# A change to a kernel

A Trainium2 kernel in Tile. Each change is traced through the code before it is run; then its result is given, and at the end why.

## The inputs

From the reference program:

~~~python
D_MODEL = 1024
BATCH = 1
SEQ = 2048
DEPTH = 1
DEC_BATCH = 1
DEC_SEQ = 32
PAST_LEN = 512
CHUNK = 64
N_META = 16
H_ATT = 4
D_QK = 64
D_V = 2 * D_QK
W_ATT = H_ATT * D_V
W_CONV = D_MODEL - W_ATT
CONV_W = 3
N_SPLIT = 8
W_IN = W_ATT * 4 + W_CONV * 4
N_BUCKETS = 32
MAX_DIST = 128
Q_BLOCK = 128
EPS = 1e-6
NEG = -1e30
SCALE = D_QK ** -0.5
kernel_name = "hybrid_diffattn_shortconv_stream_step"
f32 = jnp.float32
_drawn_inputs = setup_inputs
def setup_inputs(seed: int = 0) -> dict:
    key = jax.random.key(seed)
    ks = jax.random.split(key, 17)
    nrm = jax.random.normal
    return {
        "x_prompt": nrm(ks[0], (BATCH, SEQ, D_MODEL), f32),
        "x_sample": nrm(ks[1], (DEC_BATCH, DEC_SEQ, D_MODEL), f32),
        "cache_k": nrm(ks[2], (DEPTH, DEC_BATCH, N_META + PAST_LEN, H_ATT, 2 * D_QK), f32),
        "cache_v": nrm(ks[3], (DEPTH, DEC_BATCH, N_META + PAST_LEN, H_ATT, D_V), f32),
        "state_conv": nrm(ks[4], (DEPTH, DEC_BATCH, CONV_W - 1, W_CONV), f32),
        "meta_tokens": nrm(ks[5], (N_META, D_MODEL), f32),
        "rel_bias": 0.1 * nrm(ks[6], (N_BUCKETS, H_ATT), f32),
        "norm_g": 1.0 + 0.1 * nrm(ks[7], (DEPTH, D_MODEL), f32),
        "w_in": nrm(ks[8], (DEPTH, D_MODEL, W_IN), f32) * D_MODEL ** -0.5,
        "conv_w": nrm(ks[9], (DEPTH, CONV_W, W_CONV), f32) * CONV_W ** -0.5,
        "lambda_q1": 0.1 * nrm(ks[10], (DEPTH, D_QK), f32),
        "lambda_k1": 0.1 * nrm(ks[11], (DEPTH, D_QK), f32),
        "lambda_q2": 0.1 * nrm(ks[12], (DEPTH, D_QK), f32),
        "lambda_k2": 0.1 * nrm(ks[13], (DEPTH, D_QK), f32),
        "subln_g": 1.0 + 0.1 * nrm(ks[14], (DEPTH, D_V), f32),
        "w_out": nrm(ks[15], (DEPTH, W_ATT + W_CONV, D_MODEL), f32) * (W_ATT + W_CONV) ** -0.5,
        "final_g": 1.0 + 0.1 * nrm(ks[16], (D_MODEL,), f32),
    }
def setup_inputs(seed=0):
    import zlib
    import numpy as np
    out = dict(_drawn_inputs(seed))
    spreads = {}
    factors = {'rel_bias': 3.55, 'lambda_q1': 200.0, 'lambda_q2': 64.0, 'lambda_k2': 33.224}
    for name, (base, spread) in spreads.items():
        noise = np.random.default_rng([zlib.crc32(name.encode()), seed]).standard_normal(out[name].shape)
        drawn = base * np.exp(spread * noise) if base else spread * noise
        out[name] = __import__('jax').numpy.asarray(drawn.astype(out[name].dtype))
    for name, factor in factors.items():
        out[name] = (out[name] * factor).astype(out[name].dtype)
    return out
~~~

## The kernel

This version passes the check below.

~~~python
import math
from contextlib import ExitStack
import numpy as np
import concourse.bass as bass
import concourse.tile as tile
from concourse import mybir
from concourse.masks import make_identity
from concourse._compat import with_exitstack
F32 = mybir.dt.float32
F32R = mybir.dt.float32r
AF = mybir.ActivationFunctionType
ALU = mybir.AluOpType
AX = mybir.AxisListType
P = 128
D = 1024
KT = D // P
SEQ = 2048
NS = 32
NM = 16
NX = NS + NM
PAST = 512
H = 4
NK = NM + SEQ
QT = 512
NQ = SEQ // QT
EPS = 1e-6
NEG = -1e30
BIG = 3e38
WIN = 256
LV = WIN + P - 1
NP = (12, 6)
XB = 6
CQ, CK, CV, CZ, CB, CC, CU, CG = range(0, 32, 4)
def rel_bucket(rel):
    n = np.abs(rel)
    nf = np.maximum(n, 1).astype(np.float32)
    large = 8 + (np.log(nf / np.float32(8)) / np.float32(math.log(16.0)) * np.float32(8)).astype(np.int32)
    return np.where(rel > 0, 16, 0) + np.where(n < 8, n, np.minimum(large, 15))
@with_exitstack
def hybrid_step(ctx: ExitStack, tc: tile.TileContext, x, xT, ckT, cv, scT, rel_bias, norm_g, w_in,
                conv_w, lam_in, subln_g, w_out, final_g, ohd,
                y_p, y_s, kT_p, v_p, cT_p, kT_s, v_s, cT_s):
    nc = tc.nc
    pool = lambda name, bufs, **kw: ctx.enter_context(tc.tile_pool(name=name, bufs=bufs, **kw))
    const = pool("const", 1)
    xp = pool("xp", 1)
    wp = pool("wp", 2)
    kv = pool("kv", 1)
    pp = pool("pp", 1)
    gp = pool("gp", 8)
    rp = pool("rp", 5)
    op = pool("op", 3)
    ap = pool("ap", 2)
    sm = pool("sm", 3)
    one = pool("one", 1)
    dram = pool("dram", 1, space=bass.MemoryType.DRAM)
    ps_j = pool("ps_j", 2, space=bass.MemoryType.PSUM)
    ps_s = pool("ps_s", 3, space=bass.MemoryType.PSUM)
    ps_t = pool("ps_t", 2, space=bass.MemoryType.PSUM)
    ps_o = pool("ps_o", 1, space=bass.MemoryType.PSUM)
    V, S, G, T = nc.vector, nc.scalar, nc.gpsimd, nc.tensor
    S.preload_act_table_set("natural_log_exp_and_others")
    f32 = lambda a: a.bitcast(F32) if a.dtype == F32R else a
    dma = lambda out, in_: nc.sync.dma_start(f32(out), f32(in_))
    g_tile = lambda n=564: gp.tile([P, 564], F32, tag="g", name="g")[:, :n]
    o_tile = lambda n=QT: op.tile([P, QT], F32, tag="o", name="o")[:, :n]
    r_tile = lambda n=560: rp.tile([P, 560], F32R, tag="r", name="r")[:, :n]
    ident = const.tile([P, P], F32, name="ident")
    make_identity(nc, ident)
    ones = const.tile([P, P], F32, name="ones")
    V.memset(ones, 1.0)
    ones_r = const.tile([P, P], F32R, name="ones_r")
    V.tensor_copy(ones_r, ones)
    ng = const.tile([P, KT], F32, name="ng")
    dma(ng, norm_g.rearrange("o (k p) -> p (o k)", p=P))
    cw = const.tile([P, 3, 4], F32, name="cw")
    g2 = const.tile([P, 1], F32, name="g2")
    hist = const.tile([P, 4, 2], F32, name="hist")
    V.memset(hist, 0.0)
    scs = const.tile([P, 4, 2], F32, name="scs")
    am = [const.tile([96, 256], F32R, name=f"am{i}", tag=f"am{i}") for i in range(2)]
    ms = [const.tile([96, P], F32R, name=f"ms{i}", tag=f"ms{i}") for i in range(H)]
    for t_ in am + ms:
        V.memset(f32(t_), 0.0)
    xh, xl = {}, {}
    rbs = {}
    def x_stats(p):
        ssq = sm.tile([P, 8], F32, tag="ssq", name="ssq", bufs=1)
        for j in range(8):
            xr = one.tile([P, QT], F32, tag="xt", name="xr", bufs=XB)
            r0 = NX + QT * p + P * (j // 2)
            dma(xr, x[r0:r0 + P, 512 * (j % 2):512 * (j % 2) + 512])
            S.activation(xr, xr, AF.Square, accum_out=ssq[:, j:j + 1])
        ssp, var, r, w = (sm.tile([P, 4], F32, tag=f"x{i}", name=f"x{i}", bufs=1) for i in range(4))
        V.tensor_reduce(ssp, ssq.rearrange("p (t i) -> p t i", i=2), op=ALU.add, axis=AX.X)
        rsqrt(r, ssp, var, w, 1.0 / D)
        return r
    def x_rms(p, r):
        rb = one.tile([P, NX + QT], F32, tag="rb", name="rb")
        pb = ps_j.tile([P, 512], F32, tag="pj", name="pb")
        dg = one.tile([P, QT], F32, tag="xt", name="dg", bufs=XB)
        with tc.high_priority():
            V.tensor_tensor(by_tile(dg), ident.unsqueeze(1).broadcast_to([P, 4, P]),
                            r.unsqueeze(2).broadcast_to([P, 4, P]), op=ALU.mult)
            T.matmul(pb, lhsT=ones, rhs=dg, start=True, stop=True)
            S.copy(rb[:, :QT], pb)
        rbs[p] = rb
    sqt = lambda n: rp.tile([P, 560], F32, tag="r", name="sq")[:, :n]
    def x_load(p):
        c0 = 0 if p == 0 else NX + QT * p
        tw = NX + QT if p == 0 else QT
        if p == 0:
            acc = [None, None]
        for k in range(KT):
            xt = g_tile(tw) if p == 0 else one.tile([P, QT], F32, tag="xt", name="xt", bufs=XB)
            dma(xt, xT[P * k:P * (k + 1), c0:c0 + tw])
            xh[k] = xp.tile([P, NX + QT], F32R, tag=f"xh{k}", name=f"xh{k}")
            xl[k] = xp.tile([P, NX + QT], F32R, tag=f"xl{k}", name=f"xl{k}")
            with tc.high_priority():
                S.activation(xh[k][:, :tw], xt, AF.Copy, scale=ng[:, k:k + 1])
                V.scalar_tensor_tensor(xl[k][:, :tw], xt, ng[:, k:k + 1], f32(xh[k][:, :tw]),
                                       op0=ALU.mult, op1=ALU.subtract)
            if p == 0:
                i = (1, 0, 1, 0, 1, 0, 0, 0)[k]
                sq = sqt(tw)
                (G.tensor_tensor(sq, xt, xt, op=ALU.mult) if i else S.activation(sq, xt, AF.Square))
                if acc[i] is None:
                    acc[i] = sq
                else:
                    (G if i else V).tensor_tensor(acc[i], acc[i], sq, op=ALU.add)
        if p == 0:
            rb = one.tile([P, NX + QT], F32, tag="rb", name="rb")
            for i in range(2):
                c = slice(280 * i, 280 * (i + 1))
                var, w = (pp.tile([P, 512], F32, tag="p1", name="xv", bufs=NP[1])[:, :280] for _ in range(2))
                ps = ps_t.tile([P, 2, 256], F32, tag="pt", name="pss").rearrange("p a b -> p (a b)")[:, :280]
                parts = [a[:, c] for a in acc if a is not None]
                for j, a in enumerate(parts):
                    T.matmul(ps, lhsT=ones, rhs=a, start=(j == 0), stop=(j == len(parts) - 1))
                with tc.high_priority():
                    rsqrt(rb[:, c], ps, var, w, 1.0 / D)
            rbs[0] = rb
    def rsqrt(r, ssum, var, w, scale):
        V.tensor_scalar(var, ssum, scale, EPS, op0=ALU.mult, op1=ALU.add)
        S.activation(r, var, AF.Ln)
        S.activation(r, r, AF.Exp, scale=-0.5)
        V.tensor_tensor(w, r, r, op=ALU.mult)
        V.tensor_tensor(w, w, var, op=ALU.mult)
        V.tensor_scalar(w, w, -0.5, 1.5, op0=ALU.mult, op1=ALU.add)
        V.tensor_tensor(r, r, w, op=ALU.mult)
    def softplus_neg(out, z):
        V.tensor_scalar(out, z, -1.0, 40.0, op0=ALU.mult, op1=ALU.min)
        S.activation(out, out, AF.Exp)
        S.activation(out, out, AF.Ln, bias=1.0)
        V.scalar_tensor_tensor(out, z, -1.0, out, op0=ALU.mult, op1=ALU.max)
    pre = {}
    def w_load(col, p):
        wr = wp.tile([P, KT, P], F32, tag="wraw", name="wr")
        dma(wr, w_in[col])
        w2 = []
        for i in range(2):
            wh = wp.tile([P, KT // 2, P], F32R, tag="wh", name="wh", bufs=4)
            wl = wp.tile([P, KT // 2, P], F32R, tag="wl", name="wl", bufs=4)
            wi = wr[:, KT // 2 * i:KT // 2 * (i + 1)]
            S.copy(wh, wi)
            (V if (col in (CK, CV) if p == 0 else col in (CQ, CZ)) else G).tensor_tensor(wl, wi, f32(wh), op=ALU.subtract)
            w2.append((wh, wl))
        return w2
    def proj(col, p, evac):
        w2 = pre.pop((col, p), None) or w_load(col, p)
        if p > 0:
            blks = [(0, QT)]
        elif col < CK or CZ <= col < CC or col >= CG:
            blks = [(NM, 288), (288, 560)]
        else:
            blks = [(0, 280), (280, 560)]
        for b0, b1 in blks:
            if p == 0 and col == CV:
                ps = ps_s.tile([P, 512], F32, tag="s", name="pj")[:, :b1 - b0]
            else:
                ps = ps_j.tile([P, 512], F32, tag="pj", name="pj")[:, :b1 - b0]
            for k in range(KT):
                wh, wl = w2[k // 4]
                for i, (a, b) in enumerate(((wh, xh), (wh, xl), (wl, xh))):
                    T.matmul(ps, lhsT=a[:, k % 4], rhs=b[k][:, b0:b1],
                             start=(k == 0 and i == 0), stop=(k == KT - 1 and i == 2))
            evac(ps, b0, b1)
    ksd = [dram.tile([2, P, NK], F32, name=f"ksd{h}", tag=f"ksd{h}") for h in range(H)]
    vd = [dram.tile([2, P, 16, P], F32, name=f"vd{h}", tag=f"vd{h}") for h in range(H)]
    cat = [dram.tile([P, 4, KT, P], F32, name=f"cat{p}", tag=f"cat{p}") for p in range(NQ)]
    cat_s = dram.tile([P, KT, NS], F32, name="cat_s")
    by_tile = lambda a: a.rearrange("p (t c) -> p t c", c=P)
    sig_l = {}
    def unit_a(h, p):
        tw = NX + QT if p == 0 else QT
        f0 = NM if p == 0 else 0
        smp = slice(tw - NS, tw)
        k0 = 0 if p == 0 else NM + QT * p
        kn = f0 + QT
        st = {}
        k32, kh, kl = g_tile(tw), r_tile(tw), r_tile(tw)
        def ev_k(ps, b0, b1):
            V.tensor_tensor(k32[:, b0:b1], ps, rbs[p][:, b0:b1], op=ALU.mult)
            S.copy(kh[:, b0:b1], k32[:, b0:b1])
            G.tensor_tensor(kl[:, b0:b1], k32[:, b0:b1], f32(kh[:, b0:b1]), op=ALU.subtract)
        proj(CK + h, p, ev_k)
        dma(kT_p[h, :, k0:k0 + kn], k32[:, :kn])
        ks = [kv.tile([P, NK], F32R, tag=f"ks{c}", name=f"ks{c}") for c in range(2)]
        for c in range(2):
            for i, src in enumerate((kh, kl)):
                if p > 0:
                    dma(ks[c][64 * i:64 * i + 64, :k0], ksd[h][i, 64 * c:64 * c + 64, :k0])
                dma(ks[c][64 * i:64 * i + 64, k0:k0 + kn], src[64 * c:64 * c + 64, :kn])
        if p < NQ - 1:
            for i, src in enumerate((kh, kl)):
                dma(ksd[h][i, :, k0:k0 + kn], src[:, :kn])
        st["ks"] = ks
        if p == 0:
            dma(kT_s[h], k32[:, smp])
            kts = one.tile([P, PAST], F32, tag="xt", name="kts", bufs=XB)
            dma(kts, ckT[h, :, :PAST])
            ktn = one.tile([P, NX], F32, tag="ktn", name="ktn")
            dma(ktn[:, :NM], ckT[h, :, PAST:])
            V.tensor_copy(ktn[:, NM:], k32[:, smp])
            st["kts"] = kts, ktn
        v32t = g_tile(tw)
        def ev_v(ps, b0, b1):
            V.tensor_tensor(v32t[:, b0:b1], ps, rbs[p][:, b0:b1], op=ALU.mult)
        proj(CV + h, p, ev_v)
        vh = kv.tile([P, 16, P], F32R, tag="vh", name="vh")
        vl = kv.tile([P, 16, P], F32R, tag="vl", name="vl")
        if p > 0:
            dma(vh[:, :4 * p], vd[h][0, :, :4 * p])
            dma(vl[:, :4 * p], vd[h][1, :, :4 * p])
        new = slice(4 * p, 4 * p + 4)
        ptp, ptg = (ps_s, "s") if p == 0 else (ps_j, "pj")
        pt = ptp.tile([P, 512], F32, tag=ptg, name="ptv").rearrange("p (j d) -> p j d", d=P)
        for j in range(4):
            T.transpose(pt[:, j], v32t[:, f0 + P * j:f0 + P * (j + 1)], ident)
        v32 = one.tile([P, QT], F32, tag="xt", name="v32", bufs=XB) if p == 3 else g_tile(512)
        v32 = v32.rearrange("p (j d) -> p j d", d=P)
        S.copy(v32, pt)
        V.tensor_copy(vh[:, new], v32)
        G.tensor_tensor(vl[:, new], v32, f32(vh[:, new]), op=ALU.subtract)
        r0 = NM + QT * p
        dma(v_p[r0:r0 + QT, h].rearrange("(j q) d -> q j d", q=P), v32)
        if p < NQ - 1:
            dma(vd[h][0, :, new], vh[:, new])
            dma(vd[h][1, :, new], vl[:, new])
        if p == 0:
            pe = ptp.tile([P, 512], F32, tag=ptg, name="pte")
            pm = pe[:NM, P:2 * P]
            T.transpose(pe[:NS, :P], v32t[:, smp], ident)
            T.transpose(pm, v32t[:, :NM], ident)
            ve = one.tile([NX, P], F32, tag="ve", name="ve")
            S.copy(ve[:NS], pe[:NS, :P])
            S.copy(ve[NS:], pm)
            dma(v_s[:, h], ve[:NS])
            dma(v_p[:NM, h], ve[NS:NX])
            m = ms[h]
            S.copy(m[32:48], pm)
            S.copy(m[0:16], pm)
            V.tensor_tensor(m[64:80], pm, f32(m[32:48]), op=ALU.subtract)
            cvt = one.tile([P, 4, P], F32, tag="xt", name="cvt", bufs=XB)
            dma(cvt, cv[:PAST, h].rearrange("(j q) d -> q j d", q=P))
            cvn = one.tile([NX, P], F32, tag="cvn", name="cvn")
            dma(cvn[:NM], cv[PAST:PAST + NM, h])
            dma(cvn[NM:NX], ve[:NS])
            st["cvt"] = [cvt[:, j] for j in range(4)] + [cvn]
        st["v"] = (vh, vl)
        qh, ql, q32 = r_tile(tw), r_tile(tw), g_tile(tw)
        qs = None
        if p == 0:
            qs = one.tile([P, 2 * NS], F32, tag="qs", name="qs")
            G.memset(qs, 0.0)
        def ev_q(ps, b0, b1):
            V.scalar_tensor_tensor(q32[:, b0:b1], ps, -0.125, rbs[p][:, b0:b1], op0=ALU.mult, op1=ALU.mult)
            S.copy(qh[:, b0:b1], q32[:, b0:b1])
            G.tensor_tensor(ql[:, b0:b1], q32[:, b0:b1], f32(qh[:, b0:b1]), op=ALU.subtract)
            if p == 0 and b1 == tw:
                for c in range(2):
                    V.tensor_copy(qs[64 * c:64 * c + 64, NS * c:NS * (c + 1)], q32[64 * c:64 * c + 64, smp])
        proj(CQ + h, p, ev_q)
        qd = []
        for c in range(2):
            pair = []
            for i, src in enumerate((qh, ql)):
                q2 = one.tile([P, QT], F32R, tag=f"q{c}{i}", name=f"q{c}{i}")
                for half in range(2):
                    dma(q2[64 * half:64 * half + 64], src[64 * c:64 * c + 64, f0:f0 + QT])
                pair.append(q2)
            qd.append(pair)
        st["q"] = qd
        st["qs"] = qs
        z32, l1 = g_tile(tw), g_tile(tw)
        def ev_z(ps, b0, b1):
            V.tensor_tensor(z32[:, b0:b1], ps, rbs[p][:, b0:b1], op=ALU.mult)
            softplus_neg(l1[:, b0:b1], z32[:, b0:b1])
        proj(CZ + h, p, ev_z)
        st["z"] = (z32, l1)
        return st
    def coefs(nm, l, nch, pn, lam=None):
        n = nm.shape[1]
        lam = lam2 if lam is None else lam
        cf = sm.tile([P, 2, 5], F32, tag="cf", name="cf")[:pn, :n, :nch]
        r = sm.tile([P, 2], F32, tag="r2", name="r2")[:pn, :n]
        if nch == 1:
            V.reciprocal(cf, l)
            V.tensor_tensor(cf, cf, lam[:pn].unsqueeze(2), op=ALU.mult)
            return cf
        M = sm.tile([P, 2], F32, tag="M2", name="M2")[:pn, :n]
        V.tensor_reduce(M, nm, op=ALU.min, axis=AX.X)
        V.tensor_tensor(nm, nm, M.unsqueeze(2).broadcast_to([pn, n, nch]), op=ALU.subtract)
        S.activation(nm, nm, AF.Exp, scale=-1.0)
        V.tensor_tensor(l, l, nm, op=ALU.mult)
        V.tensor_reduce(M, l, op=ALU.add, axis=AX.X)
        V.reciprocal(r, M)
        V.tensor_tensor(r, r, lam[:pn], op=ALU.mult)
        V.tensor_tensor(cf, nm, r.unsqueeze(2).broadcast_to([pn, n, nch]), op=ALU.mult)
        return cf
    def softmax_diff(pn, chunks, mm, bz):
        nch = len(chunks)
        nm = sm.tile([P, 2, 5], F32, tag="nm", name="nm")[:pn, :, :nch]
        l = sm.tile([P, 2, 5], F32, tag="l", name="l")[:pn, :, :nch]
        pr = []
        for j, (c0, w) in enumerate(chunks):
            pr.append([pp.tile([P, 512], F32, tag=f"p{c}", name=f"p{c}", bufs=NP[c])[:pn, :w] for c in range(2)])
            for c in range(2):
                s = ps_s.tile([P, 512], F32, tag="s", name="s")[:pn, :w]
                mm(c, s, c0, w)
                if j == nch - 1:
                    V.tensor_tensor_reduce(s, s, bz[:, 512 - w:], 1.0, BIG, ALU.add, ALU.min,
                                           accum_out=nm[:, c, j:j + 1])
                else:
                    V.tensor_reduce(nm[:, c, j:j + 1], s, op=ALU.min, axis=AX.X)
                S.activation(pr[j][c], s, AF.Exp, bias=nm[:, c, j:j + 1], scale=-1.0, accum_out=l[:, c, j:j + 1])
        cf = coefs(nm, l, nch, pn)
        for j, (a0, a1) in enumerate(pr):
            G.tensor_scalar(a0, a0, cf[:, 0, j:j + 1], 1.0, op0=ALU.mult, op1=ALU.mult)
            V.scalar_tensor_tensor(a0, a1, cf[:, 1, j:j + 1], a0, op0=ALU.mult, op1=ALU.add)
        return [a0 for a0, _ in pr]
    def chunks_of(t):
        n = t + 1
        g = -(-(NM + P * n) // 512)
        cuts = [n * j // g for j in range(g + 1)]
        cols = [0] + [NM + P * c for c in cuts[1:]]
        return [(cols[j], cols[j + 1] - cols[j]) for j in range(g)]
    def cols(a, c, w):
        for (c0, cw_), tl in zip(*a):
            if c0 <= c and c + w <= c0 + cw_:
                return tl[:, c - c0:c - c0 + w]
    def post(n, o32, sq, z, l1, dst):
        sqh = op.tile([P, QT], F32R, tag="sqh", name="sqh", bufs=1)[:, :n]
        sql = op.tile([P, QT], F32R, tag="sql", name="sql", bufs=1)[:, :n]
        V.tensor_copy(sqh, sq)
        V.tensor_tensor(sql, sq, f32(sqh), op=ALU.subtract)
        ps = ps_o.tile([P, 512], F32, tag="po", name="pss")[:, :n]
        T.matmul(ps, lhsT=ones_r, rhs=sqh, start=True, stop=False)
        T.matmul(ps, lhsT=ones_r, rhs=sql, start=False, stop=True)
        f = o_tile(n)
        S.activation(f, ps, AF.Ln, scale=1.0 / P, bias=leps[:, 0:1])
        V.scalar_tensor_tensor(f, f, 0.5, l1, op0=ALU.mult, op1=ALU.add)
        S.activation(f, f, AF.Exp, scale=-1.0)
        V.scalar_tensor_tensor(o32, o32, g2[:, 0:1], f, op0=ALU.mult, op1=ALU.mult)
        G.tensor_tensor(o32, o32, z, op=ALU.mult)
        dma(dst, by_tile(o32) if n == QT else o32)
    def attend(h, p, st):
        (q0h, q0l), (q1h, q1l) = st["q"]
        qd = st["q"]
        ks, (vh, vl), (z32, l1) = st["ks"], st["v"], st["z"]
        f0 = NM if p == 0 else 0
        o32, sq = o_tile(), o_tile()
        for b in range(2):
            tl = [4 * p + 2 * b, 4 * p + 2 * b + 1]
            aa = []
            for t in tl:
                qs = slice(P * (t - 4 * p), P * (t - 4 * p + 1))
                def mm(c, ps, col, w):
                    T.matmul(ps, lhsT=qd[c][0][:, qs], rhs=ks[c][:, col:col + w], start=True, stop=False)
                    T.matmul(ps, lhsT=qd[c][1][:, qs], rhs=ks[c][:, col:col + w], start=False, stop=True)
                ch = chunks_of(t)
                aa.append((ch, softmax_diff(P, ch, mm, st["bz"])))
            po = ps_o.tile([P, 512], F32, tag="po", name="po")[:, :256]
            npair = tl[0] // 2 + 1
            for j in range(npair):
                pt = ps_t.tile([P, 2, 256], F32, tag="pt", name="pt")
                last = j == npair - 1
                if last:
                    V.memset(pt[:, 1, :P], 0.0)
                for i in range(2):
                    for qi in range(2):
                        if last and i == 1 and qi == 0:
                            continue
                        T.transpose(pt[:, i, P * qi:P * (qi + 1)], cols(aa[qi], NM + P * (2 * j + i), P), ident)
                ah = ap.tile([P, 2, 256], F32R, tag="ah", name="ah")
                al = ap.tile([P, 2, 256], F32R, tag="al", name="al")
                S.copy(ah, pt)
                V.tensor_tensor(al, pt, f32(ah), op=ALU.subtract)
                for i in range(2):
                    kt = 2 * j + i
                    T.matmul(po, lhsT=vh[:, kt], rhs=ah[:, i], start=(kt == 0), stop=False)
                    T.matmul(po, lhsT=vh[:, kt], rhs=al[:, i], start=False, stop=False)
                    T.matmul(po, lhsT=vl[:, kt], rhs=ah[:, i], start=False, stop=False)
            pm = ps_t.tile([P, 2, 256], F32, tag="pt", name="pm")[:NM, 0]
            for qi in range(2):
                T.transpose(pm[:, P * qi:P * (qi + 1)], cols(aa[qi], 0, NM), ident)
            m = am[b]
            S.copy(m[0:16], pm)
            V.tensor_tensor(m[32:48], pm, f32(m[0:16]), op=ALU.subtract)
            S.copy(m[64:80], pm)
            T.matmul(po, lhsT=ms[h], rhs=m, start=False, stop=True)
            S.copy(o32[:, 256 * b:256 * (b + 1)], po)
            S.activation(sq[:, 256 * b:256 * (b + 1)], po, AF.Square)
        post(QT, o32, sq, z32[:, f0:f0 + QT], l1[:, f0:f0 + QT], cat[p][:, :, h])
    def attend_sample(h, st):
        kts, cvt, q2, (z32, l1) = st["kts"], st["cvt"], st["qs"], st["z"]
        m = 2 * NS
        chunks = [(0, PAST), (PAST, NX)]
        bs = o_tile(160)[:m]
        for c in range(2):
            V.tensor_copy(bs[NS * c:NS * (c + 1)], st["bz"][:NS, 512 - WIN:512 - WIN + 160])
        nm = sm.tile([P, 1, 5], F32, tag="nms", name="nms", bufs=1)[:m, :, :2]
        l = sm.tile([P, 1, 5], F32, tag="ls", name="ls", bufs=1)[:m, :, :2]
        aa = []
        for j, (c0, w) in enumerate(chunks):
            s = ps_s.tile([P, 512], F32, tag="s", name="s")[:m, :w]
            T.matmul(s, lhsT=q2, rhs=kts[j], start=True, stop=True)
            lo = (0, 160 - NX, 160)
            V.tensor_tensor(s[:, w - (lo[j + 1] - lo[j]):], s[:, w - (lo[j + 1] - lo[j]):], bs[:, lo[j]:lo[j + 1]],
                            op=ALU.add)
            V.tensor_reduce(nm[:, 0, j:j + 1], s, op=ALU.min, axis=AX.X)
            a = pp.tile([P, 512], F32, tag="p0", name="as", bufs=NP[0])[:m, :w]
            S.activation(a, s, AF.Exp, bias=nm[:, 0, j:j + 1], scale=-1.0, accum_out=l[:, 0, j:j + 1])
            aa.append(a)
        cf = coefs(nm, l, 2, m, lam_s)
        for j, a in enumerate(aa):
            V.tensor_scalar(a, a, cf[:, 0, j:j + 1], None, op0=ALU.mult)
        pt = ps_t.tile([P, 5, m], F32, tag="pt", name="pts")
        aT = o_tile(5 * m).rearrange("p (j q) -> p j q", q=m)
        for j in range(5):
            kn = P if j < 4 else NX
            T.transpose(pt[:kn, j], cols((chunks, aa), P * j, kn), ident[:m, :m])
        S.copy(aT[:, :4], pt[:, :4])
        S.copy(aT[:NX, 4], pt[:NX, 4])
        po = ps_o.tile([P, 512], F32, tag="po", name="pos")[:, :m]
        for j in range(5):
            kn = P if j < 4 else NX
            T.matmul(po, lhsT=cvt[j][:kn], rhs=aT[:kn, j], start=(j == 0), stop=(j == 4))
        o32, sq = o_tile(m), o_tile(NS)
        S.copy(o32, po)
        o32 = o32[:, :NS], o32[:, NS:]
        V.tensor_tensor(o32[0], o32[0], o32[1], op=ALU.add)
        S.activation(sq, o32[0], AF.Square)
        post(NS, o32[0], sq, z32[:, NM + QT:], l1[:, NM + QT:], cat_s[:, h])
    def unit_c(u, p):
        tw = NX + QT if p == 0 else QT
        bn = tw + 4 if p == 0 else tw + 2
        ch = g_tile(bn)
        f0 = NM if p == 0 else 0
        hn = f0 + QT
        V.tensor_copy(ch[:, 0:2], hist[:, u])
        if p == 0:
            V.tensor_copy(ch[:, 2 + hn:4 + hn], scs[:, u])
        c32 = g_tile(tw)
        def ev_c(ps, b0, b1):
            V.tensor_tensor(c32[:, b0:b1], ps, rbs[p][:, b0:b1], op=ALU.mult)
            G.tensor_tensor(c32[:, b0:b1], c32[:, b0:b1], rbs[p][:, b0:b1], op=ALU.mult)
        proj(CC + u, p, ev_c)
        def spans(b0, b1):
            return [(b0, min(b1, hn), 2)] + ([(hn, b1, 4)] if b1 > hn else [])
        def ev_u(ps, b0, b1):
            for s0, s1, off in spans(b0, b1):
                V.tensor_tensor(ch[:, s0 + off:s1 + off], ps[:, s0 - b0:s1 - b0], c32[:, s0:s1], op=ALU.mult)
        proj(CU + u, p, ev_u)
        V.tensor_copy(hist[:, u], ch[:, hn:hn + 2])
        if p == 0:
            dma(cT_s[P * u:P * (u + 1)], ch[:, bn - 2:])
        if p == NQ - 1:
            dma(cT_p[P * u:P * (u + 1)], ch[:, bn - 2:])
        yc = g_tile(bn - 2)
        V.tensor_scalar(yc, ch[:, :bn - 2], cw[:, 0, u:u + 1], None, op0=ALU.mult)
        V.scalar_tensor_tensor(yc, ch[:, 1:bn - 1], cw[:, 1, u:u + 1], yc, op0=ALU.mult, op1=ALU.add)
        V.scalar_tensor_tensor(yc, ch[:, 2:], cw[:, 2, u:u + 1], yc, op0=ALU.mult, op1=ALU.add)
        t4 = g_tile(tw)
        for s0, s1, off in spans(f0, tw):
            G.tensor_tensor(yc[:, s0 + off - 2:s1 + off - 2], yc[:, s0 + off - 2:s1 + off - 2], rbs[p][:, s0:s1],
                            op=ALU.mult)
        def ev_b(ps, b0, b1):
            for s0, s1, off in spans(b0, b1):
                V.tensor_tensor(t4[:, s0:s1], ps[:, s0 - b0:s1 - b0], yc[:, s0 + off - 2:s1 + off - 2], op=ALU.mult)
        proj(CB + u, p, ev_b)
        e, zc = g_tile(tw), g_tile(tw)
        def ev_g(ps, b0, b1):
            eb = e[:, b0:b1]
            V.tensor_tensor(zc[:, b0:b1], ps, rbs[p][:, b0:b1], op=ALU.mult)
            softplus_neg(eb, zc[:, b0:b1])
            S.activation(eb, eb, AF.Exp, scale=-1.0)
            G.tensor_tensor(zc[:, b0:b1], zc[:, b0:b1], t4[:, b0:b1], op=ALU.mult)
        proj(CG + u, p, ev_g)
        V.tensor_tensor(t4[:, f0:], zc[:, f0:], e[:, f0:], op=ALU.mult)
        dma(cat[p][:, :, 4 + u], by_tile(t4[:, f0:hn]))
        if p == 0:
            dma(cat_s[:, 4 + u], t4[:, hn:])
    bvs, bzd = [], []
    lam2 = const.tile([P, 2], F32, name="lam2")
    leps = const.tile([P, 1], F32, name="leps")
    lam_s = const.tile([2 * NS, 1], F32, name="lam_s")
    def load_small():
        dma(g2, subln_g.rearrange("o p -> p o"))
        V.tensor_scalar(g2, g2, 0.8, None, op0=ALU.mult)
        dma(cw, conv_w.rearrange("o j (u p) -> p (o j) u", p=P))
        dma(scs, scT.rearrange("(u p) j -> p u j", p=P))
    def bias_rows():
        rbt = const.tile([32, H], F32, name="rbt")
        dma(rbt, rel_bias)
        oh = pp.tile([P, 512], F32, tag="p1", name="oh", bufs=NP[1])[:32, :LV]
        dma(oh, ohd)
        for h in range(H):
            pv = ps_j.tile([P, 512], F32, tag="pj", name="pv")[:, :LV]
            T.matmul(pv, lhsT=rbt[:, h:h + 1].broadcast_to([32, P]), rhs=oh, start=True, stop=True)
            bvec = pp.tile([P, 512], F32, tag="p1", name="bvec", bufs=NP[1])[:, :LV]
            S.activation(bvec, pv, AF.Copy, scale=-1.0)
            bvs.append(bvec)
    def prep_small():
        for h in range(H):
            bd = dram.tile([P, LV + 1], F32, name=f"bd{h}", tag=f"bd{h}")
            dma(bd[:, :LV], bvs[h])
            w = g_tile(512)
            G.memset(w[:, :512 - WIN], 0.0)
            src = bd[:, :]
            toep = bass.AP(tensor=src.tensor, offset=src.offset + P - 1, ap=[[LV, P], [1, WIN]])
            dma(w[:, 512 - WIN:], toep)
            V.tensor_scalar(w[:64, 448:], w[:64, 448:], -NEG, None, op0=ALU.add)
            bzd.append(dram.tile([P, 512], F32, name=f"bz{h}", tag=f"bz{h}"))
            dma(bzd[h], w)
        lt = g_tile(256).rearrange("p (a d) -> p a d", d=64)
        dma(lt, lam_in.rearrange("a d -> (a d)").partition_broadcast(P).rearrange("p (a d) -> p a d", d=64))
        V.tensor_tensor(lt[:, 0], lt[:, 0], lt[:, 1], op=ALU.mult)
        V.tensor_tensor(lt[:, 2], lt[:, 2], lt[:, 3], op=ALU.mult)
        ls = const.tile([P, 2], F32, name="ls")
        V.tensor_reduce(ls[:, 0:1], lt[:, 0], op=ALU.add, axis=AX.X)
        V.tensor_reduce(ls[:, 1:2], lt[:, 2], op=ALU.add, axis=AX.X)
        S.activation(ls, ls, AF.Exp)
        sg = const.tile([P, 2], F32, name="sg")
        V.tensor_tensor(lam2[:, 1:2], ls[:, 1:2], ls[:, 0:1], op=ALU.subtract)
        V.tensor_scalar(lam2[:, 1:2], lam2[:, 1:2], -(0.8 - 0.6), None, op0=ALU.add)
        V.memset(lam2[:, 0:1], 1.0)
        V.tensor_scalar(sg[:, 0:1], lam2[:, 1:2], -1.0, 1.0, op0=ALU.mult, op1=ALU.max)
        V.tensor_tensor(sg[:, 0:1], sg[:, 0:1], lam2[:, 1:2], op=ALU.max)
        V.reciprocal(sg[:, 1:2], sg[:, 0:1])
        V.tensor_scalar(lam2, lam2, sg[:, 1:2], None, op0=ALU.mult)
        for c in range(2):
            V.tensor_copy(lam_s[NS * c:NS * (c + 1)], lam2[NS * c:NS * (c + 1), c:c + 1])
        V.tensor_tensor(leps, sg[:, 1:2], sg[:, 1:2], op=ALU.mult)
        V.tensor_scalar(leps, leps, EPS, None, op0=ALU.mult)
    y0 = [dram.tile([P, 512], F32, name=f"y0_{t}", tag=f"y0_{t}") for t in range(17)]
    ssq0 = const.tile([P, 17], F32, name="ssq0")
    def w_half(n):
        if n == 0:
            his = [xp.tile([P, NX + QT], F32R, tag=f"xh{k}", name=f"woh{k}")[:, :512] for k in range(KT)]
            los = [xp.tile([P, NX + QT], F32R, tag=f"xl{k}", name=f"wol{k}")[:, :512] for k in range(KT)]
        else:
            ks = [kv.tile([P, NK], F32R, tag=f"ks{c}", name=f"wo{c}") for c in range(2)]
            his = [ks[k // 4][:, 512 * (k % 4):512 * (k % 4 + 1)] for k in range(KT)]
            los = [r_tile(512) for _ in range(4)]
            los += [one.tile([P, QT], F32R, tag=f"q{c}{i}", name=f"wq{c}{i}") for c in range(2) for i in range(2)]
        for k in range(KT):
            wr = g_tile(512) if n == 1 and k >= 4 else one.tile([P, QT], F32, tag="xt", name="wr", bufs=XB)
            dma(wr, w_out[P * k:P * (k + 1), 512 * n:512 * (n + 1)])
            S.copy(his[k], wr)
            (G if k % 2 else V).tensor_tensor(los[k], wr, f32(his[k]), op=ALU.subtract)
        return his, los
    def load_cat(t, rows, spare=False):
        ct = wp.tile([P, KT, P], F32, tag="wraw", name="ct")
        dma(ct[:, :, :rows], cat_s if t == 16 else cat[t // 4][:, t % 4])
        parts = []
        for i in range(2):
            c = ct[:, 4 * i:4 * i + 4, :rows]
            if spare:
                chh, cll = [pp.tile([P, 4, P], F32R, tag="p0", name="cs", bufs=NP[0]) for _ in range(2)]
            else:
                chh = wp.tile([P, 4, P], F32R, tag="wh", name="chh", bufs=4)
                cll = wp.tile([P, 4, P], F32R, tag="wl", name="cll", bufs=4) if t < 16 else chh
            S.copy(chh[:, :, :rows], c)
            lo = cll[:, :, :rows] if t < 16 else cll[:, :, rows:2 * rows]
            (V if spare or t == 16 else G).tensor_tensor(lo, c, f32(chh[:, :, :rows]), op=ALU.subtract)
            parts.append((chh, cll))
        hi, lo = ([parts[k // 4][j][:, k % 4] for k in range(KT)] for j in range(2))
        return hi, lo if t < 16 else None
    def half_product(y, c, w, rows, ssq):
        chh, cll = c
        ps = ps_j.tile([P, 512], F32, tag="pj", name="po")
        if cll is None:
            for k in range(KT):
                for i in range(2):
                    T.matmul(ps[:2 * rows], lhsT=chh[k][:, :2 * rows], rhs=w[i][k],
                             start=(k == 0 and i == 0), stop=(k == KT - 1 and i == 1))
            lo = g_tile(512)[:rows]
            S.copy(lo, ps[rows:2 * rows])
            V.tensor_tensor(y, lo, y, op=ALU.add)
        ps = ps[:rows]
        for k in range(KT if cll is not None else 0):
            for i, (a, b) in enumerate(((chh, w[0]), (cll, w[0]), (chh, w[1]))):
                T.matmul(ps, lhsT=a[k][:, :rows], rhs=b[k], start=(k == 0 and i == 0), stop=(k == KT - 1 and i == 2))
        V.tensor_tensor(y, ps, y, op=ALU.add)
        S.activation(g_tile(512)[:rows], y, AF.Square, accum_out=ssq)
    def rows_of(t):
        return (NS, 0) if t == 16 else (P, NX + P * t)
    def out_first(ts, w):
        for t in ts:
            rows, x0 = rows_of(t)
            c = load_cat(t, rows)
            y = g_tile(512)[:rows]
            dma(y, x[x0:x0 + rows, :512])
            half_product(y, c, w, rows, ssq0[:rows, t:t + 1])
            dma(y0[t][:rows], y)
    def out_rest(ts, done, w0):
        w1 = w_half(1)
        fg = [pp.tile([P, 512], F32, tag="p1", name="fg", bufs=NP[1]) for _ in range(2)]
        for n in range(2):
            dma(fg[n], final_g[512 * n:512 * (n + 1)].partition_broadcast(P))
        for t in ts:
            rows, x0 = rows_of(t)
            c = load_cat(t, rows, ts.index(t) % 2 == 1)
            y = [pp.tile([P, 512], F32, tag="p0", name="y", bufs=NP[0])[:rows] for _ in range(2)]
            if t in done:
                dma(y[0], y0[t][:rows])
            else:
                dma(y[0], x[x0:x0 + rows, :512])
                half_product(y[0], c, w0, rows, ssq0[:rows, t:t + 1])
            dma(y[1], x[x0:x0 + rows, 512:])
            ss = sm.tile([P, 1], F32, tag="ss", name="ss")[:rows]
            half_product(y[1], c, w1, rows, ss)
            var, rs, w = (sm.tile([P, 1], F32, tag=f"y{i}", name=f"y{i}")[:rows] for i in range(3))
            V.tensor_tensor(ss, ss, ssq0[:rows, t:t + 1], op=ALU.add)
            rsqrt(rs, ss, var, w, 1.0 / D)
            dst = y_s if t == 16 else y_p[P * t:P * (t + 1)]
            for n in range(2):
                V.scalar_tensor_tensor(y[n], y[n], rs, fg[n][:rows], op0=ALU.mult, op1=ALU.mult)
                dma(dst[:, 512 * n:512 * (n + 1)], y[n])
    after = (((0,), (1,), (2, 3), ()), ((0,), (1,), (2,), (3,)))
    bias_rows()
    for col in (CK, CV)[:1]:
        pre[col, 0] = w_load(col, 0)
    x_load(0)
    load_small()
    prep_small()
    for p in range(NQ):
        for h in range(H):
            st = unit_a(h, p)
            if h == 1 and p < NQ - 1:
                r = x_stats(p + 1)
            st["bz"] = one.tile([P, 512], F32, tag="bz", name="bz", bufs=1)
            dma(st["bz"], bzd[h])
            if h == H - 1 and p < NQ - 1:
                x_rms(p + 1, r)
                x_load(p + 1)
            attend(h, p, st)
            if p == 0:
                attend_sample(h, st)
            for u in after[p == NQ - 1][h]:
                unit_c(u, p)
    w0 = w_half(0)
    first = list(range(12))
    out_first(first, w0)
    out_rest(list(range(12)) + [12, 13, 16, 14, 15], first, w0)
_INS = ["x", "xT", "ckT", "cv", "scT", "rel_bias", "norm_g", "w_in", "conv_w", "lam_in", "subln_g", "w_out",
        "final_g", "ohd"]
_OUTS = [(SEQ, D), (NS, D), (H, P, NK), (NK, H, P), (512, 2), (H, P, NS), (NS, H, P), (512, 2)]
def _layout(i):
    a = {k: np.asarray(v) for k, v in i.items()}
    xs, xm, xp = a["x_sample"][0], a["meta_tokens"], a["x_prompt"][0]
    x = np.concatenate([xs, xm, xp], axis=0)
    xT = np.concatenate([xm, xp[:QT], xs, xp[QT:]], axis=0).T
    rel = np.arange(LV) - (LV - P)
    oh = np.zeros((32, LV), np.float32)
    oh[rel_bucket(rel), np.arange(LV)] += 1
    oh[15] -= 1
    d = {
        "x": x, "xT": xT,
        "ckT": a["cache_k"][0, 0].transpose(1, 2, 0),
        "cv": a["cache_v"][0, 0],
        "scT": a["state_conv"][0, 0].T,
        "w_in": a["w_in"][0].reshape(KT, P, 32, P).transpose(2, 1, 0, 3),
        "lam_in": np.concatenate([a[k] for k in ("lambda_q1", "lambda_k1", "lambda_q2", "lambda_k2")]),
        "w_out": a["w_out"][0],
        "ohd": oh,
    }
    for k in ("rel_bias", "norm_g", "conv_w", "subln_g", "final_g"):
        d[k] = a[k]
    return {k: np.ascontiguousarray(d[k]) for k in _INS}
def kernel(**inputs):
    import concourse.bacc as bacc
    from concourse.bass_utils import run_bass_kernel_spmd
    nc = bacc.Bacc("TRN2", target_bir_lowering=False, num_devices=1)
    arrays, args = {}, []
    for name, v in _layout(inputs).items():
        arrays[f"in_{name}"] = v
        args.append(nc.dram_tensor(f"in_{name}", v.shape, mybir.dt.from_np(v.dtype), kind="ExternalInput").ap())
    for i, shape in enumerate(_OUTS):
        args.append(nc.dram_tensor(f"out_{i}", shape, F32, kind="ExternalOutput").ap())
    with tile.TileContext(nc, schedule_with_timeline_sim=True) as tc:
        hybrid_step(tc, *args)
    r = run_bass_kernel_spmd(nc, [arrays], core_ids=[0])
    o = [np.asarray(r.results[0][f"out_{i}"]) for i in range(len(_OUTS))]
    c = np.ascontiguousarray
    return (o[0][None], o[1][None],
            c(o[2].transpose(2, 0, 1))[None, None], o[3][None, None], c(o[4].T)[None, None],
            c(o[5].transpose(2, 0, 1))[None, None], o[6][None, None], c(o[7].T)[None, None])
~~~

## The check

Each version is built for the chip and then run in the instruction-level simulator with its race detector on. The run must end, and the outputs must be finite and agree with the reference within bounds. A version can fail by a data race, a semaphore race, a deadlock, NaN or inf, wrong values, a read of memory that it has not written, or a refusal by the build. The simulator fills memory that was never written with NaN and refuses most reads of bytes that still belong to an earlier tile. Tile gives a tile its slot at its first write; tiles of one tag take their slots in the order in which the code first writes them, while other ready work may be reordered; a deadlock over slots is found when the kernel is built. The race detector takes semaphore waits and drains, with what follows from them, as order. Queue order serves between TensorE's matmuls and transposes, except in the row-tile case below; on another engine it does not order a compute instruction's write after an earlier compute instruction's read, whatever the distance. It also counts as data races, when nothing orders them, two engines on one PSUM bank and 32-partition quadrant, reads included; two matmuls from different row tiles of one tiling mode into one bank and quadrant; and two Pool instructions in which different Q7 cores both read or both write the same 16 partitions, the cores being counted from each operand's start partition. A wait on an engine's compute instruction covers its earlier compute instructions. Most reads of SBUF or PSUM bytes last written under another tensor's name are refused, padding included.

## Change 1, to the kernel above

~~~diff
--- before.py
+++ after.py
@@ -48,7 +48,6 @@
     kv = pool("kv", 1)
     pp = pool("pp", 1)
     gp = pool("gp", 8)
-    rp = pool("rp", 5)
     op = pool("op", 3)
     ap = pool("ap", 2)
     sm = pool("sm", 3)
@@ -64,7 +63,7 @@
     dma = lambda out, in_: nc.sync.dma_start(f32(out), f32(in_))
     g_tile = lambda n=564: gp.tile([P, 564], F32, tag="g", name="g")[:, :n]
     o_tile = lambda n=QT: op.tile([P, QT], F32, tag="o", name="o")[:, :n]
-    r_tile = lambda n=560: rp.tile([P, 560], F32R, tag="r", name="r")[:, :n]
+    ks_tile = lambda c: kv.tile([P, NK], F32R, tag=f"ks{c}", name=f"ks{c}", bufs=2)
     ident = const.tile([P, P], F32, name="ident")
     make_identity(nc, ident)
     ones = const.tile([P, P], F32, name="ones")
@@ -105,7 +104,11 @@
             T.matmul(pb, lhsT=ones, rhs=dg, start=True, stop=True)
             S.copy(rb[:, :QT], pb)
         rbs[p] = rb
-    sqt = lambda n: rp.tile([P, 560], F32, tag="r", name="sq")[:, :n]
+    def sqt(k, n):
+        if k == 0:
+            sqs[:] = [f32(ks_tile(c))[:, 560 * j:560 * (j + 1)] for _ in range(2) for c in range(2) for j in range(3)]
+        return sqs[k][:, :n]
+    sqs = []
     def x_load(p):
         c0 = 0 if p == 0 else NX + QT * p
         tw = NX + QT if p == 0 else QT
@@ -122,7 +125,7 @@
                                        op0=ALU.mult, op1=ALU.subtract)
             if p == 0:
                 i = (1, 0, 1, 0, 1, 0, 0, 0)[k]
-                sq = sqt(tw)
+                sq = sqt(k, tw)
                 (G.tensor_tensor(sq, xt, xt, op=ALU.mult) if i else S.activation(sq, xt, AF.Square))
                 if acc[i] is None:
                     acc[i] = sq
@@ -155,7 +158,7 @@
         V.scalar_tensor_tensor(out, z, -1.0, out, op0=ALU.mult, op1=ALU.max)
     pre = {}
     def w_load(col, p):
-        wr = wp.tile([P, KT, P], F32, tag="wraw", name="wr")
+        wr = wp.tile([P, KT, P], F32, tag="wraw", name="wr", bufs=3)
         dma(wr, w_in[col])
         w2 = []
         for i in range(2):
@@ -163,7 +166,7 @@
             wl = wp.tile([P, KT // 2, P], F32R, tag="wl", name="wl", bufs=4)
             wi = wr[:, KT // 2 * i:KT // 2 * (i + 1)]
             S.copy(wh, wi)
-            (V if (col in (CK, CV) if p == 0 else col in (CQ, CZ)) else G).tensor_tensor(wl, wi, f32(wh), op=ALU.subtract)
+            (V if (col in (CQ, CK) if p == 0 else col in (CQ, CZ)) else G).tensor_tensor(wl, wi, f32(wh), op=ALU.subtract)
             w2.append((wh, wl))
         return w2
     def proj(col, p, evac):
@@ -198,22 +201,48 @@
         k0 = 0 if p == 0 else NM + QT * p
         kn = f0 + QT
         st = {}
-        k32, kh, kl = g_tile(tw), r_tile(tw), r_tile(tw)
+        q32 = g_tile(tw)
+        qd = [[one.tile([P, QT], F32R, tag=f"q{c}{i}", name=f"q{c}{i}", bufs=2) for i in range(2)] for c in range(2)]
+        qs = None
+        if p == 0:
+            qs = one.tile([P, 2 * NS], F32, tag="qs", name="qs")
+            G.memset(qs, 0.0)
+        def ev_q(ps, b0, b1):
+            V.scalar_tensor_tensor(q32[:, b0:b1], ps, -0.125, rbs[p][:, b0:b1], op0=ALU.mult, op1=ALU.mult)
+            e = min(b1, f0 + QT)
+            for c in range(2):
+                r = slice(64 * c, 64 * c + 64)
+                hi, lo = (t_[r, b0 - f0:e - f0] for t_ in qd[c])
+                S.copy(hi, q32[r, b0:e])
+                G.tensor_tensor(lo, q32[r, b0:e], f32(hi), op=ALU.subtract)
+            if p == 0 and b1 == tw:
+                for c in range(2):
+                    V.tensor_copy(qs[64 * c:64 * c + 64, NS * c:NS * (c + 1)], q32[64 * c:64 * c + 64, smp])
+        proj(CQ + h, p, ev_q)
+        for c in range(2):
+            r, o = slice(64 * c, 64 * c + 64), slice(64 - 64 * c, 128 - 64 * c)
+            for t_ in qd[c]:
+                dma(t_[o], t_[r])
+        st["q"] = qd
+        st["qs"] = qs
+        k32 = g_tile(tw)
+        ks = [ks_tile(c) for c in range(2)]
+        if p > 0:
+            for c in range(2):
+                dma(ks[c][:, :k0], ksd[h][c, :, :k0])
         def ev_k(ps, b0, b1):
             V.tensor_tensor(k32[:, b0:b1], ps, rbs[p][:, b0:b1], op=ALU.mult)
-            S.copy(kh[:, b0:b1], k32[:, b0:b1])
-            G.tensor_tensor(kl[:, b0:b1], k32[:, b0:b1], f32(kh[:, b0:b1]), op=ALU.subtract)
+            e = min(b1, kn)
+            for c in range(2):
+                r, o = slice(64 * c, 64 * c + 64), slice(64 - 64 * c, 128 - 64 * c)
+                d = slice(k0 + b0, k0 + e)
+                S.copy(ks[c][r, d], k32[r, b0:e])
+                G.tensor_tensor(ks[c][o, d], k32[r, b0:e], f32(ks[c][r, d]), op=ALU.subtract)
         proj(CK + h, p, ev_k)
         dma(kT_p[h, :, k0:k0 + kn], k32[:, :kn])
-        ks = [kv.tile([P, NK], F32R, tag=f"ks{c}", name=f"ks{c}") for c in range(2)]
-        for c in range(2):
-            for i, src in enumerate((kh, kl)):
-                if p > 0:
-                    dma(ks[c][64 * i:64 * i + 64, :k0], ksd[h][i, 64 * c:64 * c + 64, :k0])
-                dma(ks[c][64 * i:64 * i + 64, k0:k0 + kn], src[64 * c:64 * c + 64, :kn])
         if p < NQ - 1:
-            for i, src in enumerate((kh, kl)):
-                dma(ksd[h][i, :, k0:k0 + kn], src[:, :kn])
+            for c in range(2):
+                dma(ksd[h][c, :, k0:k0 + kn], ks[c][:, k0:k0 + kn])
         st["ks"] = ks
         if p == 0:
             dma(kT_s[h], k32[:, smp])
@@ -268,30 +297,6 @@
             dma(cvn[NM:NX], ve[:NS])
             st["cvt"] = [cvt[:, j] for j in range(4)] + [cvn]
         st["v"] = (vh, vl)
-        qh, ql, q32 = r_tile(tw), r_tile(tw), g_tile(tw)
-        qs = None
-        if p == 0:
-            qs = one.tile([P, 2 * NS], F32, tag="qs", name="qs")
-            G.memset(qs, 0.0)
-        def ev_q(ps, b0, b1):
-            V.scalar_tensor_tensor(q32[:, b0:b1], ps, -0.125, rbs[p][:, b0:b1], op0=ALU.mult, op1=ALU.mult)
-            S.copy(qh[:, b0:b1], q32[:, b0:b1])
-            G.tensor_tensor(ql[:, b0:b1], q32[:, b0:b1], f32(qh[:, b0:b1]), op=ALU.subtract)
-            if p == 0 and b1 == tw:
-                for c in range(2):
-                    V.tensor_copy(qs[64 * c:64 * c + 64, NS * c:NS * (c + 1)], q32[64 * c:64 * c + 64, smp])
-        proj(CQ + h, p, ev_q)
-        qd = []
-        for c in range(2):
-            pair = []
-            for i, src in enumerate((qh, ql)):
-                q2 = one.tile([P, QT], F32R, tag=f"q{c}{i}", name=f"q{c}{i}")
-                for half in range(2):
-                    dma(q2[64 * half:64 * half + 64], src[64 * c:64 * c + 64, f0:f0 + QT])
-                pair.append(q2)
-            qd.append(pair)
-        st["q"] = qd
-        st["qs"] = qs
         z32, l1 = g_tile(tw), g_tile(tw)
         def ev_z(ps, b0, b1):
             V.tensor_tensor(z32[:, b0:b1], ps, rbs[p][:, b0:b1], op=ALU.mult)
@@ -350,8 +355,8 @@
             if c0 <= c and c + w <= c0 + cw_:
                 return tl[:, c - c0:c - c0 + w]
     def post(n, o32, sq, z, l1, dst):
-        sqh = op.tile([P, QT], F32R, tag="sqh", name="sqh", bufs=1)[:, :n]
-        sql = op.tile([P, QT], F32R, tag="sql", name="sql", bufs=1)[:, :n]
+        sqh, sql = (ap.tile([P, 2, 256], F32R, tag=t_, name="sqh").rearrange("p a b -> p (a b)")[:, :n]
+                    for t_ in ("ah", "al"))
         V.tensor_copy(sqh, sq)
         V.tensor_tensor(sql, sq, f32(sqh), op=ALU.subtract)
         ps = ps_o.tile([P, 512], F32, tag="po", name="pss")[:, :n]
@@ -560,10 +565,10 @@
             his = [xp.tile([P, NX + QT], F32R, tag=f"xh{k}", name=f"woh{k}")[:, :512] for k in range(KT)]
             los = [xp.tile([P, NX + QT], F32R, tag=f"xl{k}", name=f"wol{k}")[:, :512] for k in range(KT)]
         else:
-            ks = [kv.tile([P, NK], F32R, tag=f"ks{c}", name=f"wo{c}") for c in range(2)]
+            ks = [ks_tile(c) for c in range(2)]
             his = [ks[k // 4][:, 512 * (k % 4):512 * (k % 4 + 1)] for k in range(KT)]
-            los = [r_tile(512) for _ in range(4)]
-            los += [one.tile([P, QT], F32R, tag=f"q{c}{i}", name=f"wq{c}{i}") for c in range(2) for i in range(2)]
+            los = [one.tile([P, QT], F32R, tag=f"q{c}{i}", name=f"wq{c}{i}", bufs=2) for _ in range(2) for c in range(2)
+                   for i in range(2)]
         for k in range(KT):
             wr = g_tile(512) if n == 1 and k >= 4 else one.tile([P, QT], F32, tag="xt", name="wr", bufs=XB)
             dma(wr, w_out[P * k:P * (k + 1), 512 * n:512 * (n + 1)])
@@ -571,7 +576,7 @@
             (G if k % 2 else V).tensor_tensor(los[k], wr, f32(his[k]), op=ALU.subtract)
         return his, los
     def load_cat(t, rows, spare=False):
-        ct = wp.tile([P, KT, P], F32, tag="wraw", name="ct")
+        ct = wp.tile([P, KT, P], F32, tag="wraw", name="ct", bufs=3)
         dma(ct[:, :, :rows], cat_s if t == 16 else cat[t // 4][:, t % 4])
         parts = []
         for i in range(2):
@@ -640,18 +645,21 @@
                 dma(dst[:, 512 * n:512 * (n + 1)], y[n])
     after = (((0,), (1,), (2, 3), ()), ((0,), (1,), (2,), (3,)))
     bias_rows()
-    for col in (CK, CV)[:1]:
-        pre[col, 0] = w_load(col, 0)
+    pre[CQ, 0] = w_load(CQ, 0)
     x_load(0)
     load_small()
     prep_small()
     for p in range(NQ):
         for h in range(H):
+            bz = one.tile([P, 512], F32, tag="bz", name="bz", bufs=2)
+            if (h, p) != (0, 0):
+                dma(bz, bzd[h])
             st = unit_a(h, p)
             if h == 1 and p < NQ - 1:
                 r = x_stats(p + 1)
-            st["bz"] = one.tile([P, 512], F32, tag="bz", name="bz", bufs=1)
-            dma(st["bz"], bzd[h])
+            if (h, p) == (0, 0):
+                dma(bz, bzd[h])
+            st["bz"] = bz
             if h == H - 1 and p < NQ - 1:
                 x_rms(p + 1, r)
                 x_load(p + 1)
@@ -692,7 +700,7 @@
 def kernel(**inputs):
     import concourse.bacc as bacc
     from concourse.bass_utils import run_bass_kernel_spmd
-    nc = bacc.Bacc("TRN2", target_bir_lowering=False, num_devices=1)
+    nc = bacc.Bacc("TRN2", target_bir_lowering=False, num_devices=1, dynamic_dma_scratch_size=1024)
     arrays, args = {}, []
     for name, v in _layout(inputs).items():
         arrays[f"in_{name}"] = v
~~~

### Trace

**Step 1. Hunks in order.**
- `rp` pool removed, with `r_tile`. `ks_tile(c)` gives tags `ks0`/`ks1` two slots each in `kv`.
- `sqt(k, n)` now slices ks tiles as F32.
- `wraw` goes to three slots, in both users.
- At p=0, `wl` for CQ and CK is on VectorE; CV moves to Pool.
- `unit_a` runs Q first. `ev_q` writes hi/lo straight into `qd` (two slots a tag), and a DMA copies the other half. `ev_k` writes straight into `ks`, lo on Pool with a partition shift. `ksd[h]` is now indexed by c.
- `post` takes `sqh`/`sql` from tags `ah`/`al`.
- `w_half(1)` uses eight `q` tiles instead of four r and four q.
- `bz` gets two slots and loads earlier. The preload is CQ.
- `dynamic_dma_scratch_size=1024`.

**Step 2. Is there space?** Bytes per partition:
- const about 6112; xp 16×2240 = 35840.
- wp 12288+8192+8192 = 28672.
- kv 4×8256+16384 = 49408.
- pp 18×2048 = 36864; gp 8×2272 = 18176; op 6144; ap 8192; sm about 1376.
- one: xt 12288, rb 2240, ktn 192, ve 512, cvn 512, qs 256, q 16384, bz 4096, together 36480.

The total is 227264. The SBUF page of the Trainium skill gives 224 KiB active, 229376; less a 1024-byte scratch that is about 228,200. It fits by about 900. The old total is 211712 of about 212,800, margin about 1,100, so the model agrees with a passing build. Every DMA is issued by `nc.sync`, so a small software-descriptor scratch starves nothing.

**Step 3. Sums of squares in ks slots.** `sqs` holds twelve slices, and k = 0..7 uses indices 0–2 in the first ks0 tile, 3–5 in ks1, 6–7 in the second ks0. A slice ends at 1680, below 2064. The fourth tile is never written and so takes no slot; `coefs` already leaves `r` unwritten when `nch == 1`. `acc[1]` is slice 0, `acc[0]` is slice 1. The matmuls `rhs=a` read written columns 0..559 only. `ks` for h=0 gets a slot after those matmuls. Sound.

**Step 4. Does the new K layout compute the same product?** For c=1, hi sits in rows 64–127 and lo in 0–63, the reverse of before. `dma(t_[o], t_[r])` gives each q tile the same 64 rows in both halves, so the contraction over 128 rows is still q·(hi+lo). `ksd[h][c]` stores and reloads the same layout. Columns at p=0: blocks (0,280) and (280,560), e = 280 and then min(560,528) = 528, so d covers 0..528. At p=1, k0 = 528 and d = 528..1040, with 0..528 reloaded. At p=3, d = 1552..2064 = NK. Every column is written.

**Step 5. Q columns.** At p=0 blocks are (16,288) and (288,560), giving tile columns 0..272 and 272..512. `smp` is 528:560, in the second block, and `q32[..., smp]` is written before the `qs` copies. Values hold.

**Step 6. Slots and deadlock.** `bz`, q and ks of head h wait for attend of h-2, earlier in the code. For (0,0) `bz` is loaded after `unit_a`; `bzd` is written by `prep_small` before. `vh` keeps one slot as before. In `post`, `ah` and `al` are each taken once after the last pair has been used, and `sqh` dies at its matmul. `w_half(1)` makes eight q tiles over four tags with two slots, all free once the last `attend` is done. No cycle appears.

**Step 7. Operands of the new instructions.** `S.copy(ks[c][r, d], k32[r, b0:e])` is on 64 partitions at 0 or 64. `G.tensor_tensor(ks[c][o, d], k32[r, b0:e], f32(ks[c][r, d]))` has both inputs at one start and its output 64 away, all in SBUF; Pool touches no PSUM. The check counts Pool cores "from each operand's start partition", so differing starts are foreseen. F32R is written by an engine. Legal as far as shown.

**Step 8. Pool neighbours.** Every Pool instruction printed in the old code starts at partition 0, `kl`, `ql`, `wl`, `a0` and `o32` among them. Counted from the operand's start, core 4 handles partitions 64–79 in a full one. In the new `ev_k`, c=0 reads 0–63 and writes 64–127, both with cores 0–3. For c=1, cores 0–3 read 64–127 and write 0–63. Between themselves c=0 and c=1 touch different groups when reading, and different groups when writing. Against a full Pool instruction they do not: cores 4–7 there read and write 64–127. The same holds for `ev_q` with c=1.

**Step 9. Is such a pair ordered?** After K at p=0, h=0 comes `w_load(CV, 0)`, whose `wl` subtraction is now on Pool over 128 partitions. It waits for `wr`'s DMA, for `S.copy(wh, wi)`, and for its slot. With four `wh` and `wl` slots and two halves a weight, CV takes CQ's slots, whose readers were TensorE and VectorE at p=0. None of those waits names `ev_k`'s Pool instruction. Pool's queue is no barrier between the cores: the GPSIMD page of the Trainium skill says a core starts the next instruction as soon as its own share is done, while others still write. So `ev_k` c=0 (cores 0–3 writing 64–127) and `wl` (cores 4–7 writing 64–127) can be unordered, on different addresses but the same 16-partition groups.

**Step 10. Does the rule need the same bytes?** Its wording speaks of partitions and includes reads against reads, beside the PSUM rule that is also free of addresses. If the same bytes were needed, no pair here would meet: `q32`, `k32` and the lo rows are each touched by one Pool mapping, and the reuse of the squares' ks slots is ordered through the TensorE matmuls. By the wording as it stands, the pair counts. Similar neighbours recur: `a0` in `softmax_diff` and `o32` in `post` beside the next head's `ev_q`.

**Step 11. Other DMA order.** `dma(t_[o], t_[r])` reads what ACT and Pool wrote and writes the other half; Tile tracks both, and `attend`'s matmul reads after it. The `ksd` store follows both halves. These close.

**Step 12. Forecast.** Arithmetic, slots and space hold, space narrowly. The fault expected first is a race between partition-shifted Pool instructions of `ev_q`/`ev_k` and full-width Pool neighbours, since nothing printed orders their cores. Doubt remains over whether the detector wants shared bytes, in which case the version would pass.

Verdict before the run: it fails with a data race (chance of passing: 42 in 100).

### Result

The version deadlocked.

~~~text
DeadlockException: Deadlock detected!
Tile qs_1204 (needed by I-1205, InstMemset from kernel.py::209) is waiting for a slot of tag 'qs' (without tag= or offset=, a tile's tag is its name) of pool 'one' (bufs=1); all of that tag's slots are held by qs_353.
Tile ktn_1361 (needed by I-1362, InstDMACopy from kernel.py::63) is waiting for a slot of tag 'ktn' (without tag= or offset=, a tile's tag is its name) of pool 'one' (bufs=1); all of that tag's slots are held by ktn_500.
Tile cvn_1454 (needed by I-1455, InstDMACopy from kernel.py::63) is waiting for a slot of tag 'cvn' (without tag= or offset=, a tile's tag is its name) of pool 'one' (bufs=1); all of that tag's slots are held by cvn_593.
Tile ks0_200 (needed by I-224, InstTensorTensor from kernel.py::129) is waiting for a slot of tag 'ks0' (without tag= or offset=, a tile's tag is its name) of pool 'kv' (bufs=2); all of that tag's slots are held by ks0_198, ks0_199.
Tile pj_434 (needed by I-435, InstMatmult from kernel.py::188) is waiting for a slot of tag 'pj' (without tag= or offset=, a tile's tag is its name) of pool 'ps_j' (bufs=2); all of that tag's slots are held by pj_355, pj_385.
Tile wh_921 (needed by I-923, InstTensorCopy from kernel.py::168) is waiting for a slot of tag 'wh' (without tag= or offset=, a tile's tag is its name) of pool 'wp' (bufs=4); all of that tag's slots are held by wh_426, wh_430, wh_600, wh_604.
Tile wr_1120 (needed by I-1121, InstDMACopy from kernel.py::63) is waiting for a slot of tag 'wraw' of pool 'wp' (bufs=3); all of that tag's slots are held by wr_1055, wr_919, wr_983.
Tile bz_2094 (needed by I-2095, InstDMACopy from kernel.py::63) is waiting for a slot of tag 'bz' (without tag= or offset=, a tile's tag is its name) of pool 'one' (bufs=2); all of that tag's slots are held by bz_1197, bz_347.
[cut]
~~~

## Trying a fix

Step 3 reads the comprehension wrongly. `ks_tile(c)` stands in the element expression, so it is called for every `j`: twelve tiles, not four. Indices 0, 1 and 2 are three separate `ks0` tiles, matching `ks0_198`, `ks0_199` and `ks0_200`, for two slots. The square at k=0 becomes `acc[1]` and the one at k=1 becomes `acc[0]`; both live until the `ones` matmuls after k=7. The square at k=2, the Pool multiply at line 129 (I-224), needs a third slot, and those matmuls need its sum: a cycle. The rest of the printed message likely follows from the missing `rbs[0]`; its end is cut. The change's new `sqt` set this off. A repair must call `ks_tile` once per three slices. Three tiles suffice for eight squares. The eight `q` tiles in `w_half(1)` are meant singly.

~~~diff
--- before.py
+++ after.py
@@ -107,5 +107,5 @@
     def sqt(k, n):
         if k == 0:
-            sqs[:] = [f32(ks_tile(c))[:, 560 * j:560 * (j + 1)] for _ in range(2) for c in range(2) for j in range(3)]
+            sqs[:] = [t_[:, 560 * j:560 * (j + 1)] for t_ in [f32(ks_tile(c)) for c in (0, 1, 0)] for j in range(3)]
         return sqs[k][:, :n]
     sqs = []
~~~

Squares 0–2 share the first `ks0`, 3–5 the `ks1`, 6–7 the second `ks0`: two slots of one tag and one of the other, so all eight are written and the sums finish. Slices end at 1680 of 2064 columns, and space is unchanged with about 900 bytes to spare. The deadlock hid the race check: the partition-shifted Pool subtractions in `ev_q` and `ev_k` beside full-width Pool work may now be reported, which keeps the odds near even. Chance of passing: 50 in 100.

The patched version passed the check.

The pass confirms that one `ks_tile` call per three slices ends the cycle, and the check reported no race in `ev_q` or `ev_k`; the patched version was not run on a chip. The patch cures the fault and gives up no part of the change: the squares still sit in the `ks` slots, and the ninth slice is unused. The "must" of the try is too strict: four calls, `ks0` and `ks1` in turn with two slices each, would also keep to two slots a tag.

## Why change 1 failed

The deciding rule joins two things: Python evaluates a comprehension's element expression anew for every combination of its loop variables, and a tag lends only as many slots as its `bufs`, as the message states. Before the change `sqt` also made one tile per square, but from `rp` with five slots, so the two live accumulators left three for the squares still to be added.

On a chip. The build stops while the instructions are being ordered, so no program exists and nothing reaches a chip.

The trace in hindsight. Step 3's "indices 0–2 in the first ks0 tile, 3–5 in ks1" was never tested by counting the calls. Indices 0, 1, 2, 6 and 7 are five separate `ks0` tiles, and 3, 4 and 5 are three `ks1` tiles. "The fourth tile is never written" falls too: of twelve tiles, the unwritten ones would be indices 8 to 11. Holding two accumulators against `bufs=2` would have shown the fault. Step 6, "No cycle appears", skipped these tiles, and step 12's "Arithmetic, slots and space hold" repeats the error for the slots.

Steps 8 to 10 led to a forecast of a Pool race. The patched version keeps those lines of `ev_q` and `ev_k` and passes, so the check found no such race. Step 9's "can be unordered" was not established, since the waits that Tile emits are not printed.

The space sum in step 2 recounts to 227264.

To carry over. When a tile-making helper is called in a loop or a comprehension, count its calls over the loop variables that enclose the call. Then compare the tiles of one tag that must be live together, accumulators included, with `bufs`.
